# Hybrid stick-breaking and forgetting attention, then a PEER expert feed-forward layer

A Trainium2 kernel in Tile, and a series of changes to it. Each change is traced through the code, then its result is given.

The kernel projects 512 tokens plus 16 memory tokens, runs eight stick-breaking and eight softmax heads, merges them, adds the residual and selects experts by product keys. Nearly all large products use high and low F32R halves in three matmul passes accumulated in PSUM. Up to the main loop, PE and Pool keep code order while small generators are stepped from lanes between projection pieces. Expert activations for blocks 5 to 31 are computed early and parked in `a_scr`, and the gate matrix is parked in `g_scr`. The main loop then runs every engine in code order over "A" (compute), "R" (reload) and "V" (value) items, loading four items ahead, with tile dependencies and the slots of each tag ordering engines against each other.

## The inputs

The reference program's inputs, by name, type and shape:

~~~text
x: float32 [1, 512, 2048]
meta_tokens: float32 [16, 2048]
norm_mix: float32 [1, 2048]
w_in: float32 [1, 2048, 7176]
b_forget: float32 [1, 8]
fox_q_gain: float32 [1, 128]
fox_k_gain: float32 [1, 128]
sb_out_gain: float32 [1, 1024]
fox_out_gain: float32 [1, 1024]
w_out: float32 [1, 2048, 2048]
norm_ffn: float32 [1, 2048]
peer_w_query: float32 [1, 2048, 2048]
peer_sub_keys: float32 [1, 8, 2, 128, 128]
peer_u: float32 [1, 16384, 2048]
peer_v: float32 [1, 16384, 2048]
~~~

## The kernel

This version passes the check below. Parts that the changes do not touch are left out, as marked.

~~~python
import math
from contextlib import ExitStack
import concourse.bass as bass
import concourse.tile as tile
from concourse import mybir
from concourse.masks import make_identity
from concourse._compat import with_exitstack
F32 = mybir.dt.float32
F32R = mybir.dt.float32r
F16 = mybir.dt.float16
BF16 = mybir.dt.bfloat16
I32 = mybir.dt.int32
U32 = mybir.dt.uint32
AF = mybir.ActivationFunctionType
OP = mybir.AluOpType
AX = mybir.AxisListType
PSUM = bass.MemoryType.PSUM
DRAM = bass.MemoryType.DRAM
P = 128
T = 512
NM = 16
S = T + NM
D = 2048
KD = D // P
NH = 8
NTB = T // P
TOPK = 16
PH = 8
TD0 = 128
TD = T - TD0
NDB = TD // P
EPS = 1e-6
NEG = -1e30
H = D // 2
GB = 32
NGB = TD // GB
GSC = 2.0 ** 15
NPRE = 32
GWAIT = 16
JC = 4
LEAD = 4
class Lanes:
    def __init__(self):
        self.q = {}
    def add(self, lane, gen, wait, m=False):
        self.q.setdefault(lane, []).append([gen, wait, m])
    def busy(self, lane):
        return bool(self.q.get(lane))
    def _step(self, lane):
        t = self.q[lane][0]
        try:
            t[1], t[2] = next(t[0])
        except StopIteration:
            self.q[lane].pop(0)
            return True
        return False
# ... lines 57 to 69 left out
    def catch_up(self, lane, n):
        while len(self.q.get(lane, ())) > n:
            self._step(lane)
    def drain(self):
        while any(self.q.values()):
            for lane in list(self.q):
                if self.q[lane]:
                    self._step(lane)
@with_exitstack
def hymba_peer(ctx: ExitStack, tc: tile.TileContext, xT, w_in, w_fl, b_fg, g_mix, g_q, g_k, g_merge,
# ... lines 80 to 82 left out
    def pool(name, bufs=1, **kw):
        return tc.tile_pool(name=name, bufs=bufs, **kw)
# ... lines 85 to 90 left out
    g_scr = scr.tile([NGB, P, P, GB], F32, name="g_scr")
    a_scr = scr.tile([NPRE, P, TD], F32, name="a_scr")
    h_scr = scr.tile([T, D], F32, name="h_scr")
    nc.scalar.preload_act_table_set("natural_log_exp_and_others")
    ident = cst.tile([P, P], F32, name="ident")
    make_identity(nc, ident)
    identb = cst.tile([P, P], BF16, name="identb")
# ... lines 98 to 102 left out
    ones = cst.tile([P, P], F32, name="ones")
    nc.vector.memset(ones, 1.0)
    eps = cst.tile([P, 1], F32, name="eps")
    nc.vector.memset(eps, EPS)
    tmpc = tmpp.tile([P, P], F32, name="tmpc")
    nones = fc.tile([P, P], F32R, name="nones")
    nc.vector.memset(tmpc, -1.0)
    nc.vector.tensor_copy(nones, tmpc)
    ntri = fc.tile([P, P], F32R, name="ntri")
    tmpd = tmpp.tile([P, P], F32, name="tmpd")
# ... lines 113 to 115 left out
    msb = fc.tile([P, 2 * P], BF16, name="msb")
# ... lines 117 to 119 left out
    mfx = fc.tile([P, P], BF16, name="mfx")
# ... lines 121 to 123 left out
    sel = fc.tile([NH, NH], F32R, name="sel")
    self32 = tmpp.tile([NH, NH], F32, name="self32")
    nc.vector.memset(self32, -1.0)
    nc.gpsimd.affine_select(self32, self32, pattern=[[-1, NH]], compare_op=OP.is_equal, fill=0.0,
                            base=0, channel_multiplier=1)
    nc.vector.tensor_copy(sel, self32)
    iota16 = cst.tile([P, TOPK], F32, name="iota16")
    nc.gpsimd.iota(iota16, pattern=[[1, TOPK]], base=0, channel_multiplier=0,
                   allow_small_or_imprecise_dtypes=True)
    iotar = tmpp.tile([P, P], F32, name="iotar")
    nc.gpsimd.iota(iotar, pattern=[[1, P]], base=0, channel_multiplier=0,
                   allow_small_or_imprecise_dtypes=True)
    iotah = cst.tile([P, P], F16, name="iotah")
    nc.vector.tensor_copy(iotah, iotar)
    tmp.close()
    gmix = cst.tile([P, KD], F32, name="gmix")
    nc.sync.dma_start(gmix, g_mix)
    gffn = cst.tile([P, KD], F32, name="gffn")
    nc.sync.dma_start(gffn, g_ffn)
    gmer = cst.tile([P, KD], F32, name="gmer")
    nc.sync.dma_start(gmer, g_merge)
    gq = cst.tile([P, 1], F32, name="gq")
    nc.sync.dma_start(gq, g_q)
    gqs = cst.tile([P, 1], F32, name="gqs")
    scale = 1.0 / math.sqrt(P)
    nc.vector.tensor_scalar(gqs, gq, scale, None, op0=OP.mult)
    gk = cst.tile([P, 1], F32, name="gk")
    nc.sync.dma_start(gk, g_k)
    bfg = cst.tile([NH, 1], F32, name="bfg")
    nc.sync.dma_start(bfg, b_fg)
    def rsqrt(pl, ss, n, shape, tag):
        def tl(n):
            if callable(pl):
                return pl(shape, F32, n + tag)
            return pl.tile(shape, F32, name=n + tag, tag=n, bufs=1)
        va = tl("rs_v")
        nc.scalar.activation(va, ss, AF.Identity, bias=eps[:shape[0]], scale=1.0 / n)
        y = tl("rs_y")
        t = tl("rs_t")
        nc.scalar.activation(t, va, AF.Ln)
        nc.scalar.activation(y, t, AF.Exp, scale=-0.5)
        nc.vector.tensor_tensor(t, y, y, op=OP.mult)
        nc.vector.scalar_tensor_tensor(t, va, -0.5, t, op0=OP.mult, op1=OP.mult)
        nc.vector.scalar_tensor_tensor(y, t, 1.5, y, op0=OP.add, op1=OP.mult)
        return y
    def split(hi, lo, src, lo_eng=None):
        nc.scalar.copy(hi, src)
        (lo_eng or nc.vector).tensor_tensor(lo, src, hi.bitcast(F32), op=OP.subtract)
    lanes = Lanes()
    ordered = {mybir.EngineType.PE, mybir.EngineType.Pool}
    psfx = ExitStack()
    mnx = ExitStack()
    mnx.enter_context(tc.manual_schedule(engines=ordered))
    psF = psfx.enter_context(pool("psF", 1, space=PSUM))
    def pj(name):
        return psF.tile([P, 512], F32, name=name, tag="pj", bufs=4)
    def pmisc(name):
        return psF.tile([P, 512], F32, name=name, tag="m", bufs=1)
    def project(wsrc, hh, hl, ranges, nm, lo_eng=None, ps=None, hfs=(0, 1)):
        ps = ps or [pj(f"pj_{nm}_{i}") for i in range(len(ranges))]
        for hf in hfs:
            wr = wp.tile([P, KD // 2, P], F32, name=f"wr_{nm}_{hf}", tag="wr", bufs=2)
            nc.sync.dma_start(wr, wsrc[:, hf * 8:hf * 8 + 8, :])
            for qd in range(2):
                wh = wp.tile([P, 4, P], F32R, name=f"wh_{nm}_{hf}{qd}", tag="wh", bufs=4)
                wl = wp.tile([P, 4, P], F32R, name=f"wl_{nm}_{hf}{qd}", tag="wl", bufs=4)
                split(wh, wl, wr[:, qd * 4:qd * 4 + 4, :], lo_eng)
                for kk in range(4):
                    k = hf * 8 + qd * 4 + kk
                    for n, (wt, ht) in enumerate(((wh, hh), (wh, hl), (wl, hh))):
                        for i, (lo, hi) in enumerate(ranges):
                            nc.tensor.matmul(ps[i][:, :hi - lo], wt[:, kk, :], ht[k][:, lo:hi],
                                             start=(k == 0 and n == 0), stop=(k == KD - 1 and n == 2))
                lanes.piece()
        return ps
    with ExitStack() as fctx:
        rawx = ExitStack()
        raw = rawx.enter_context(pool("raw", 16))
        KV = [(0, 264), (264, 528)]
        QR = [(NM, S)]
        raws = [None] * 16
        with ExitStack() as actx:
            at = actx.enter_context(pool("at", 2))
            qk = actx.enter_context(pool("qk", 1))
            def t2(shape, dtype, name):
                return at.tile(shape, dtype, name=name, tag="t2", bufs=15)
            hh, hl = [], []
            flr = raw.tile([P, KD, NH], F32, name="flr", tag="raw")
            nc.sync.dma_start(flr, w_fl)
            flh = raw.tile([P, KD, NH], F32R, name="flh", tag="raw")
            fll = raw.tile([P, KD, NH], F32R, name="fll", tag="raw")
            split(flh, fll, flr)
            ssq = raw.tile([P, S], F32, name="ssq", tag="raw")
            rstd = raw.tile([P, S], F32, name="rstd", tag="rstd", bufs=1)
            fps = [pj(f"pfl{i}") for i in range(2)]
            q0 = pj("pq0")
            wq0 = {}
            for k in range(KD):
                if k % 8 == 0:
                    wr = wp.tile([P, KD // 2, P], F32, name=f"wr_q0_{k}", tag="wr", bufs=2)
                x = raw.tile([P, S], F32, name=f"xr{k}", tag="raw")
                nc.sync.dma_start(x, xT[:, k, :])
                if k % 8 == 0:
                    nc.sync.dma_start(wr, w_in[0][:, k:k + 8, :])
                if k % 4 == 0:
                    wh = wp.tile([P, 4, P], F32R, name=f"wh_q0_{k}", tag="wh", bufs=4)
                    wl = wp.tile([P, 4, P], F32R, name=f"wl_q0_{k}", tag="wl", bufs=4)
                    split(wh, wl, wr[:, k % 8:k % 8 + 4, :])
                sq = t2([P, S], F32, f"sq{k}")
                nc.scalar.activation(sq, x, AF.Square)
                if k == 0:
                    nc.gpsimd.tensor_copy(ssq, sq)
                else:
                    nc.gpsimd.tensor_tensor(ssq, ssq, sq, op=OP.add)
                xg = t2([P, S], F32, f"xg{k}")
                nc.vector.tensor_scalar(xg, x, gmix[:, k:k + 1], None, op0=OP.mult)
                a = big.tile([P, S], F32R, name=f"hh{k}", tag="hh")
                b = big.tile([P, S], F32R, name=f"hl{k}", tag="hl")
                split(a, b, xg)
                hh.append(a)
                hl.append(b)
                for n, (wt, ft, ht) in enumerate(((wh, flh, a), (wh, flh, b), (wl, fll, a))):
                    se = dict(start=(k == 0 and n == 0), stop=(k == KD - 1 and n == 2))
                    nc.tensor.matmul(q0, wt[:, k % 4, :], ht[:, NM:], **se)
                    for i, (lo, hi) in enumerate(KV):
                        nc.tensor.matmul(fps[i][:NH, :264], ft[:, k, :], ht[:, lo:hi], **se)
            for i, (lo, hi) in enumerate(KV):
                pm = pmisc(f"pss{i}")
                nc.tensor.matmul(pm[:, :264], ones, ssq[:, lo:hi], start=True, stop=True)
                y = rsqrt(t2, pm[:, :264], D, [P, 264], f"n{i}")
                nc.vector.tensor_copy(rstd[:, lo:hi], y)
            fb_ = raw.tile([NH, S], F32, name="fb", tag="raw")
            for i, (lo, hi) in enumerate(KV):
                nc.vector.tensor_tensor(fb_[:, lo:hi], fps[i][:NH, :264], rstd[:NH, lo:hi], op=OP.mult)
            nc.scalar.activation(fb_, fb_, AF.Identity, bias=bfg)
            fa_ = raw.tile([NH, S], F32, name="fa", tag="raw")
            nc.scalar.activation(fa_, fb_, AF.Abs)
            nc.scalar.activation(fa_, fa_, AF.Exp, scale=-1.0)
            nc.scalar.activation(fa_, fa_, AF.Ln, bias=1.0)
            nc.vector.scalar_tensor_tensor(fa_, fb_, 0.0, fa_, op0=OP.min, op1=OP.subtract)
            nc.vector.memset(fb_, 1.0)
            fc_ = raw.tile([NH, S], F32, name="fc", tag="raw")
            nc.vector.tensor_tensor_scan(fc_, fb_, fa_, 0.0, op0=OP.mult, op1=OP.add)
            fch = qk.tile([NH, S], F32R, name="fch")
            fcl = qk.tile([NH, S], F32R, name="fcl")
            split(fch, fcl, fc_)
            ssg = [raw.tile([P, T], F32, name=f"ssg{i}", tag="ssm", bufs=2) for i in range(2)]
            def qk_tiles(h):
                r = {}
                for nm, w in (("q", T), ("k", S)):
                    r[nm + "h"] = at.tile([P, w], F32R, name=f"{nm}h{h}", tag=nm + "h")
                    r[nm + "l"] = at.tile([P, w], F32R, name=f"{nm}l{h}", tag=nm + "l")
                return r
# ... lines 277 to 280 left out
                def g():
                    pm = pmisc(f"pv{c}").rearrange("p (b d) -> p b d", d=P)
                    for b in range(4):
                        nc.tensor.transpose(pm[:, b, :], vt[:, NM + b * P:NM + b * P + P], ident)
                    split(vh[:, :4, :], vl[:, :4, :], pm)
                    yield 1, True
                    pm = pmisc(f"pvm{c}")
                    nc.tensor.transpose(pm[:NM, :P], vt[:, :NM], ident)
                    split(vh[:NM, 4, :], vl[:NM, 4, :], pm[:NM, :P])
                return g()
            def v_tiles(c):
                lanes.catch_up("att", 1)
                return (at.tile([P, 5, P], F32R, name=f"vh{c}", tag="vh"),
                        at.tile([P, 5, P], F32R, name=f"vl{c}", tag="vl"))
            def finish_head(c, po):
                r = raw.tile([P, T], F32, name=f"o{c}", tag="raw")
# ... lines 297 to 301 left out
                else:
                    sq = t2([P, T], F32, f"osq{c}")
                    nc.gpsimd.tensor_tensor(sq, r, r, op=OP.mult)
                    nc.gpsimd.tensor_tensor(sg, sg, sq, op=OP.add)
            def pass3(ah, al, bh, bl):
                return ((ah, bh), (ah, bl), (al, bh))
            units = [(P, 512, [(2, 0, 256), (3, 256, 256)]), (P, 384, [(1, 0, 128)]),
                     (P, 512, [(0, 0, 0)]), (NM, 512, [(4, 0, 0)])]
            def sb_att(c, q, vh, vl):
                zs, sps, wts = {}, {}, {}
                po = []
                def zmm(ui):
                    rows, w, blks = units[ui]
                    z = zs[ui] = psZ.tile([P, 512], F32, name=f"z{c}_{ui}", tag="z")
                    for bi, (b, off, t0) in enumerate(blks):
                        ks = slice(NM + b * P, NM + b * P + P) if b < 4 else slice(0, NM)
                        n = T - t0
                        for pi, (kk, qq) in enumerate(pass3(q["kh"], q["kl"], q["qh"], q["ql"])):
                            nc.tensor.matmul(z[:rows, off:off + n], kk[:, ks], qq[:, t0:],
                                             start=(bi == 0 and pi == 0), stop=(pi == 2),
                                             skip_group_check=bi > 0)
                        if b < 4:
                            mw = 256 if b == 3 else 128
                            nc.tensor.matmul(z[:, off:off + mw], identb, msb[:, 256 - mw:],
                                             start=False, stop=True, skip_group_check=True)
                    a = t2([P, 512], F32, f"a{c}_{ui}")
                    nc.scalar.activation(a[:rows, :w], z[:rows, :w], AF.Abs)
                    nc.scalar.activation(a[:rows, :w], a[:rows, :w], AF.Exp, scale=-1.0)
                    nc.scalar.activation(a[:rows, :w], a[:rows, :w], AF.Ln, bias=1.0)
                    nc.vector.scalar_tensor_tensor(a[:rows, :w], z[:rows, :w], 0.0, a[:rows, :w],
                                                   op0=OP.max, op1=OP.add)
                    sh = t2([P, 512], F32R, f"sh{c}_{ui}")
                    sl = t2([P, 512], F32R, f"sl{c}_{ui}")
                    split(sh[:rows, :w], sl[:rows, :w], a[:rows, :w])
                    sps[ui] = [(sh, sl, off, t0) for b, off, t0 in blks]
                def summ(ui):
                    rows, w, blks = units[ui]
                    z = zs[ui]
                    later = [x for y in range(ui) for x in sps[y]]
                    for bi, (b, off, t0) in enumerate(blks):
                        n = T - t0
                        sh, sl = sps[ui][bi][:2]
                        for s_h, s_l, so, st0 in later + sps[ui][bi + 1:]:
                            for st in (s_h, s_l):
                                nc.tensor.matmul(z[:rows, off + st0 - t0:off + n], nones[:, :rows],
                                                 st[:, so:so + T - st0],
                                                 start=False, stop=True, skip_group_check=True)
                        for st in (sh, sl):
                            nc.tensor.matmul(z[:rows, off:off + n], ntri[:rows, :rows], st[:rows, off:off + n],
                                             start=False, stop=True, skip_group_check=True)
                    wt = t2([P, 512], F32, f"w{c}_{ui}")
                    nc.scalar.activation(wt[:rows, :w], z[:rows, :w], AF.Exp)
                    wh = t2([P, 512], F32R, f"wh{c}_{ui}")
                    wl = t2([P, 512], F32R, f"wl{c}_{ui}")
                    nc.vector.tensor_copy(wh[:rows, :w], wt[:rows, :w])
                    nc.vector.tensor_tensor(wl[:rows, :w], wt[:rows, :w], wh[:rows, :w].bitcast(F32),
                                            op=OP.subtract)
                    wts[ui] = wh, wl
                def av(ui):
                    rows, w, blks = units[ui]
                    if ui == 0:
                        po.append(psF.tile([P, 512], F32, name=f"po{c}", tag="o", bufs=1))
                    wh, wl = wts[ui]
                    for bi, (b, off, t0) in enumerate(blks):
                        n = T - t0
                        for pi, (vv, ww) in enumerate(pass3(vh[:rows, b, :], vl[:rows, b, :], wh, wl)):
                            f = ui == 0 and bi == 0 and pi == 0
                            nc.tensor.matmul(po[0][:, t0:], vv, ww[:rows, off:off + n],
                                             start=f, stop=True, skip_group_check=not f)
                zmm(0)
                zmm(1)
                yield 2, False
                summ(0)
                yield 1, False
                av(0)
                zmm(2)
                summ(1)
                yield 1, False
                av(1)
                zmm(3)
                yield 2, False
                summ(2)
                yield 1, False
                av(2)
                summ(3)
                yield 2, False
                av(3)
                finish_head(c, po[0])
            def sb_head(h):
                c = h
                q = qk_tiles(c)
                ps = project(w_in[h], hh, hl, QR, f"sq{h}") if h else [q0]
                x = t2([P, T], F32, f"xq{c}")
                nc.vector.scalar_tensor_tensor(x, ps[0], scale, rstd[:, NM:], op0=OP.mult, op1=OP.mult)
# ... lines 396 to 427 left out
            def fox_att(h, q, vh, vl):
                c = 8 + h
                pts = [[at.tile([P, T - b * P], F32R, name=f"p{x}{c}{b}", tag=f"p{x}{b}", bufs=1)
# ... lines 431 to 433 left out
                def zmm(tb):
                    wd = NM + P * (tb + 1)
                    rngs = [(0, wd)] if wd <= 512 else [(0, 272), (272, wd)]
                    zs = []
                    for ri, (lo, hi) in enumerate(rngs):
                        z = psZ.tile([P, 512], F32, name=f"fz{c}{tb}{ri}", tag="z")
                        zs.append(z)
                        for pi, (qq, kk) in enumerate(pass3(q["qh"], q["ql"], q["kh"], q["kl"])):
                            nc.tensor.matmul(z[:, :hi - lo], qq[:, tb * P:tb * P + P], kk[:, lo:hi],
                                             start=(pi == 0), stop=False)
                        for fi, ff in enumerate((fch, fcl)):
                            nc.tensor.matmul(z[:, :hi - lo], sel[:, h:h + 1].to_broadcast([NH, P]), ff[:, lo:hi],
                                             start=False, stop=(fi == 1))
                        if hi == wd:
                            nc.tensor.matmul(z[:, hi - lo - P:hi - lo], identb, mfx, start=False, stop=True,
                                             skip_group_check=True)
                    mx = at.tile([P, 4], F32, name=f"mx{c}{tb}", tag="mx", bufs=4)
                    for ri, (lo, hi) in enumerate(rngs):
                        nc.vector.reduce_max(mx[:, ri:ri + 1], zs[ri][:, :hi - lo], axis=AX.X)
                    if len(rngs) == 2:
                        nc.vector.tensor_tensor(mx[:, 0:1], mx[:, 0:1], mx[:, 1:2], op=OP.max)
                    nc.vector.tensor_scalar(mx[:, 2:3], mx[:, 0:1], -1.0, None, op0=OP.mult)
                    sm = at.tile([P, 4], F32, name=f"sm{c}{tb}", tag="sm", bufs=4)
                    pn = pns[tb] = t2([P, S], F32, f"pn{c}{tb}")
                    for ri, (lo, hi) in enumerate(rngs):
                        nc.scalar.activation(pn[:, lo:hi], zs[ri][:, :hi - lo], AF.Exp, bias=mx[:, 2:3],
                                             accum_out=sm[:, ri:ri + 1])
                    if len(rngs) == 2:
                        nc.vector.tensor_tensor(sm[:, 0:1], sm[:, 0:1], sm[:, 1:2], op=OP.add)
                    nc.vector.reciprocal(sm[:, 2:3], sm[:, 0:1])
                    nc.vector.tensor_scalar(pn[:, :wd], pn[:, :wd], sm[:, 2:3], None, op0=OP.mult)
                def tr(tb):
                    pn = pns[tb]
                    pm = pmisc(f"pt{c}{tb}") if tb < 3 else psZ.tile([P, 512], F32, name=f"pt{c}{tb}", tag="z")
                    for b in range(tb + 1):
                        nc.tensor.transpose(pm[:, b * P:b * P + P], pn[:, NM + b * P:NM + b * P + P], ident)
                    for b in range(tb + 1):
                        o = (tb - b) * P
                        split(pts[0][b][:, o:o + P], pts[1][b][:, o:o + P], pm[:, b * P:b * P + P])
# ... lines 473 to 489 left out
                po = psF.tile([P, 512], F32, name=f"po{c}", tag="o", bufs=1)
# ... lines 491 to 508 left out
            def gate(h, ge):
                ps = project(w_in[48 + h], hh, hl, QR, f"fg{h}")
                nc.vector.tensor_tensor(ge, ps[0], rstd[:, NM:], op=OP.mult)
                nc.scalar.activation(ge, ge, AF.Exp, scale=-1.0)
                nc.vector.tensor_scalar(ge, ge, 1.0, None, op0=OP.add)
                nc.vector.reciprocal(ge, ge)
                nc.gpsimd.tensor_tensor(raws[8 + h], raws[8 + h], ge, op=OP.mult)
# ... lines 516 to 524 left out
        hbn = pr.tile([P, D], F32, name="hbn")
        acc = pr.tile([P, D], F32, name="acc")
        g0 = pr.tile([P, P], F32, name="g0")
        dots = pr.tile([P, 2, PH, TOPK], F32, name="dots")
        coef = pr.tile([P, PH, TOPK], F32, name="coef")
        idx0 = pr.tile([P, P], I32, name="idx0")
        bh, bl = [], []
        with ExitStack() as mctx:
# ... lines 533 to 535 left out
            def merge(i):
                ps = psF.tile([P, 512], F32, name=f"pgs{i}", tag="o", bufs=1)
                nc.tensor.matmul(ps, ones, ssg[i], start=True, stop=True)
                rs = rsqrt(mt, ps, NH * P, [P, T], f"g{i}")
                for h in range(NH):
                    c = i * 8 + h
                    m = mt.tile([P, T], F32, name=f"mx{c}", tag="mx", bufs=2)
                    nc.vector.scalar_tensor_tensor(m, raws[c], gmer[:, c:c + 1], rs, op0=OP.mult, op1=OP.mult)
                    mh[c] = mg.tile([P, T], F32R, name=f"mh{c}", tag="mh")
                    ml[c] = raw.tile([P, T], F32R, name=f"ml{c}", tag="raw")
# ... lines 546 to 548 left out
            for h in range(4, NH):
                gate(h, mt.tile([P, T], F32, name=f"ge{h}", tag="ge"))
# ... lines 551 to 553 left out
            ss2 = mt.tile([P, T], F32, name="ss2", bufs=1)
            def residual(c, ps):
                x = mt.tile([P, T], F32, name=f"xres{c}", tag="mx", bufs=2)
                nc.sync.dma_start(x, xT[:, c, NM:])
                r = mt.tile([P, T], F32, name=f"h2_{c}", tag="h2")
                nc.vector.tensor_tensor(r, ps[0], x, op=OP.add)
                hg = mt.tile([P, T], F32, name=f"hg{c}", tag="hg", bufs=1)
                nc.vector.tensor_scalar(hg, r, gffn[:, c:c + 1], None, op0=OP.mult)
                a = big.tile([P, T], F32R, name=f"bh{c}", tag="hh")
                b = big.tile([P, T], F32R, name=f"bl{c}", tag="hl")
                split(a, b, hg)
                bh.append(a)
                bl.append(b)
                if c == 0:
                    nc.gpsimd.tensor_tensor(ss2, r, r, op=OP.mult)
                else:
                    sq = mt.tile([P, T], F32, name=f"s2q{c}", tag="ge")
                    nc.gpsimd.tensor_tensor(sq, r, r, op=OP.mult)
                    nc.gpsimd.tensor_tensor(ss2, ss2, sq, op=OP.add)
                def g():
                    pm = pmisc(f"ph{c}")
                    for b in range(NTB):
                        nc.tensor.transpose(pm[:, b * P:b * P + P], r[:, b * P:b * P + P], ident)
                    hn = mt.tile([P, T], F32, name=f"hn{c}", tag="hn", bufs=1)
                    nc.scalar.copy(hn, pm)
                    nc.sync.dma_start(h_scr.rearrange("(b p) (c d) -> c p b d", p=P, d=P)[c],
                                      hn.rearrange("p (b d) -> p b d", d=P))
                    yield 1, True
                    pm = pmisc(f"phg{c}")
                    nc.tensor.transpose(pm[:, :P], hg[:, :P], ident)
                    nc.scalar.copy(hbn[:, c * P:c * P + P], pm[:, :P])
                lanes.add("misc", g(), 1, True)
            first = [project(w_out[c], mh, ml, [(0, T)], f"wo{c}", hfs=(0,)) for c in range(3)]
            for c in range(KD):
                ps = project(w_out[c], mh, ml, [(0, T)], f"wo{c}", ps=first[c] if c < 3 else None,
                             hfs=(1,) if c < 3 else (0, 1))
                residual(c, ps)
            lanes.drain()
            ssf = big.tile([P, T], F32, name="ssf", tag="ssf", bufs=1)
            nc.gpsimd.tensor_copy(ssf, ss2)
        rawx.close()
        hbd = ctx.enter_context(pool("hbd", 1, side="right"))
        dh = [hbd.tile([P, TD], F32R, name=f"dh{k}") for k in range(KD)]
        dl = [hbd.tile([P, TD], F32R, name=f"dl{k}") for k in range(KD)]
        rtx = ExitStack()
        rtp = rtx.enter_context(pool("rtp", 1, side="right"))
        rt = [rtp.tile([P, 4, P], F32, name=f"rt{b}") for b in range(NDB)]
        res = rtp.tile([P, NTB, 3, P], F32, name="res")
        nc.sync.dma_start(acc, h_scr[:P, :])
        with ExitStack() as qctx:
            qp = qctx.enter_context(pool("qp", 2))
            rcol = qp.tile([P, NTB], F32, name="rcol", bufs=1)
            def norm2():
                ps = psF.tile([P, 512], F32, name="ps2", tag="o", bufs=1)
                nc.tensor.matmul(ps, ones, ssf, start=True, stop=True)
                rsf = rsqrt(lambda sh, dt, n: qp.tile(sh, dt, name=n, **(
# ... lines 610 to 616 left out
                for k in range(KD):
                    yield 3, False
                    x = qp.tile([P, TD], F32, name=f"hd{k}", tag="hd")
# ... lines 620 to 624 left out
            def topk(h, sc):
                v1 = qp.tile([P, NTB, 2, TOPK], F32, name=f"v1_{h}", tag="v1")
                i1 = qp.tile([P, NTB, 2, TOPK], U32, name=f"i1_{h}", tag="i1")
# ... lines 628 to 638 left out
                cd = qp.tile([P, NTB, TOPK, TOPK], F32, name=f"cd_{h}", tag="cd", bufs=1)
                bv = qp.tile([P, NTB, TOPK], F32, name=f"bv_{h}", tag="bv")
                bj = qp.tile([P, NTB, TOPK], U32, name=f"bj_{h}", tag="bj")
# ... lines 642 to 655 left out
                ab = qp.tile([P, 2, NTB * TOPK], U32, name=f"ab_{h}", tag="ab")
# ... lines 657 to 659 left out
                abf = qp.tile([P, 2, NTB * TOPK], F32, name=f"abf_{h}", tag="abf")
                nc.vector.tensor_copy(abf, ab)
                i1f = qp.tile([P, NTB, 2, TOPK], F32, name=f"i1f_{h}", tag="i1f")
                nc.vector.tensor_copy(i1f, i1)
                hs = slice(h * TOPK, h * TOPK + TOPK)
                for p in range(2):
                    oh = qp.tile([P, NTB * TOPK, TOPK], F32, name=f"oh_{h}{p}", tag="oh")
# ... lines 667 to 674 left out
                gx = qp.tile([P, NTB, TOPK], F32, name=f"gx_{h}", tag="gx")
                nc.vector.tensor_tensor(gx, bv, bv[:, :, 0:1].to_broadcast([P, NTB, TOPK]), op=OP.subtract)
                nc.scalar.activation(gx, gx, AF.Exp)
                gs = qp.tile([P, 2, NTB], F32, name=f"gs_{h}", tag="gs")
# ... lines 679 to 682 left out
            def score(c, qt, key, scs):
                z = psZ.tile([P, 512], F32, name=f"zs{c}", tag="z")
                for b in range(NTB):
                    nc.tensor.matmul(z[:, b * P:b * P + P], qt[:, b * P:b * P + P], key, start=True, stop=True)
                sc = qp.tile([P, NTB, P], F32, name=f"sc{c}", tag="sc", bufs=3)
                for b in range(NTB):
                    nc.scalar.activation(sc[:, b, :], z[:, b * P:b * P + P], AF.Copy, scale=rcol[:, b:b + 1])
                scs.append(sc)
                if len(scs) == 2:
                    topk(c // 2, scs)
                return
                yield
            for h in range(PH):
                scs = []
                for p in range(2):
                    c = 2 * h + p
                    key = qp.tile([P, P], F32, name=f"key{c}", tag="key")
                    nc.sync.dma_start(key, keysT[:, c, :])
                    ps = project(w_q[c], bh, bl, [(0, T)], f"wq{c}", nc.gpsimd)
                    qt = qp.tile([P, T], F32, name=f"qt{c}", tag="qt")
                    nc.scalar.copy(qt, ps[0])
                    lanes.add("misc", score(c, qt, key, scs), 1)
            lanes.drain()
    bigx.close()
    order = [(x, h * TOPK + i) for h in range(PH) for x in range(2) for i in range(TOPK)]
    rows = {}
    def fetch(n):
        if n < len(order):
            x, s = order[n]
            r = rows[n] = gt.tile([P, D], F32, name=f"gr{x}_{s}", tag="gr")
            nc.gpsimd.indirect_dma_start(
                out=r, out_offset=None, in_=(u, v)[x],
                in_offset=bass.IndirectOffsetOnAxis(ap=idx0[:, s:s + 1], axis=0))
    def consume(n):
# ... lines 717 to 736 left out
    done = [0, 0.0]
    def advance(n):
        done[1] += n
        want = min(nwork, int(nwork * done[1] / (0.985 * (2 * P + 2 * (P - NPRE)))))
        while done[0] < want:
            consume(done[0])
            done[0] += 1
    dn = ctx.enter_context(pool("dn", 1))
    vs = ctx.enter_context(pool("vs", 2))
    def dense_a(j):
        ps = psZ.tile([P, 512], F32, name=f"pa{j}", tag="z")
        project(uT[j], dh, dl, [(0, TD)], f"u{j}", nc.gpsimd, ps=[ps])
        g = dn.tile([P, TD], F32, name=f"ga{j}", tag="ga", bufs=2)
        nc.scalar.activation(g, ps[:, :TD], AF.Gelu)
        return g
    gpl = rtx.enter_context(pool("gpl", 1, side="right"))
    def slots():
        nc.vector.scalar_tensor_tensor(idx0, res[:, 0, 0, :], float(P), res[:, 0, 1, :],
                                       op0=OP.mult, op1=OP.add)
        nc.vector.tensor_copy(g0, res[:, 0, 2, :])
        for b in range(NDB):
            pm = pmisc(f"prt{b}")
            for j in range(3):
                nc.tensor.transpose(pm[:, j * P:j * P + P], res[:, b + 1, j, :], ident)
            nc.vector.tensor_copy(rt[b][:, 0:2, :].rearrange("p a b -> p (a b)"), pm[:, :2 * P])
            g16 = gpl.tile([P, P], F16, name=f"g16_{b}", tag="g16")
            nc.scalar.activation(g16, pm[:, 2 * P:3 * P], AF.Copy, scale=GSC)
            nc.vector.tensor_copy(rt[b][:, 2, :], g16)
            nc.vector.scalar_tensor_tensor(rt[b][:, 3, :], pm[:, 2 * P:3 * P], GSC, rt[b][:, 2, :],
                                           op0=OP.mult, op1=OP.subtract)
            yield 1, True
        for blk in range(NGB):
            st = gpl.tile([P, P, GB], F32, name=f"stg{blk}", tag="stg", bufs=2)
            for q4 in range(GB // 4):
                ohs = []
                for q in range(4):
                    t = blk * GB + q4 * 4 + q
                    b, c = divmod(t, P)
                    oi = gpl.tile([P, P], F16, name=f"oi{t}", tag="oi", bufs=8)
                    nc.vector.tensor_scalar(oi, iotah, rt[b][:, 0, c:c + 1], None, op0=OP.is_equal)
                    oj = gpl.tile([P, 2, P], F16, name=f"oj{t}", tag="oj", bufs=8)
                    for x in range(2):
                        nc.vector.tensor_scalar(oj[:, x, :], iotah, rt[b][:, 1, c:c + 1],
                                                rt[b][:, 2 + x, c:c + 1], op0=OP.is_equal, op1=OP.mult)
                    ohs.append((oi, oj))
                yield 1, False
                pg = pj(f"pg{blk}_{q4}")
                for q, (oi, oj) in enumerate(ohs):
                    for x in range(2):
                        f = q == 0 and x == 0
                        nc.tensor.matmul(pg[:, q * P:q * P + P], oi, oj[:, x, :], start=f,
                                         stop=True, skip_group_check=not f)
                nc.scalar.activation(st.rearrange("p j t -> p t j")[:, q4 * 4:q4 * 4 + 4, :],
                                     pg.rearrange("p (t j) -> p t j", j=P), AF.Copy, scale=1.0 / GSC)
            nc.sync.dma_start(g_scr[blk], st)
    lanes.add("g", slots(), GWAIT, True)
    for j in range(LEAD + 1, NPRE):
        nc.sync.dma_start(a_scr[j], dense_a(j))
    lanes.drain()
    mnx.close()
    rtx.close()
    psfx.close()
    psO = ctx.enter_context(pool("psO", 1, space=PSUM))
    vp = ctx.enter_context(pool("vp", 2, side="right"))
    gt = ctx.enter_context(pool("gt", 3))
    accd = [vp.tile([P, D], F32, name=f"accd{b}", bufs=1) for b in range(NDB)]
    g_view = g_scr.rearrange("b i j t -> i b j t")
    v_view = v.rearrange("(i j) d -> j i d", j=P)
    items = [("A", j) for j in range(LEAD + 1)]
    for c in range(P // JC):
        for half in range(2):
            for jj in range(JC):
                if jj % 2 == 0:
                    ja = c * JC + half * 2 + jj // 2 + LEAD
                    if LEAD < ja < P:
                        items.append(("A" if ja >= NPRE else "R", ja))
                items.append(("V", c * JC + jj, half))
    g4, ga, wu, wv, pp, po = {}, {}, {}, {}, {}, {}
    def kind(t):
        return items[t][0] if 0 <= t < len(items) else ""
    def load(t):
        if t >= len(items):
            return
        k, j = items[t][:2]
        if k != "V":
            if k == "R":
                ga[j] = dn.tile([P, TD], F32, name=f"gb{j}", tag="gb", bufs=2)
                nc.sync.dma_start(ga[j], a_scr[j])
            else:
                wu[j] = [wp.tile([P, KD // 2, P], F32, name=f"wr_u{j}_{x}", tag="wr", bufs=2) for x in range(2)]
                for x in range(2):
                    nc.sync.dma_start(wu[j][x], uT[j][:, x * 8:x * 8 + 8, :])
        else:
            half = items[t][2]
            wv[j, half] = vs.tile([P, H], F32, name=f"vr{half}_{j}", tag="vr", bufs=3)
            nc.sync.dma_start(wv[j, half], v_view[j][:, half * H:half * H + H])
    def load_g(t):
        if kind(t) and kind(t) in "AR" and items[t][1] % 4 == 0:
            j = items[t][1]
            g4[j // 4] = vs.tile([P, NGB, 4, GB], F32, name=f"g4_{j}", tag="g4")
            nc.sync.dma_start(g4[j // 4], g_view[:, :, j:j + 4, :])
    def split_u(j):
        r = []
        for x in range(4):
            wh = wp.tile([P, 4, P], F32R, name=f"wh_u{j}_{x}", tag="wh", bufs=4)
            wl = wp.tile([P, 4, P], F32R, name=f"wl_u{j}_{x}", tag="wl", bufs=4)
            split(wh, wl, wu[j][x // 2][:, x % 2 * 4:x % 2 * 4 + 4, :], nc.gpsimd)
            r.append((wh, wl))
        wu[j] = r
    def split_v(j, half, eng):
        r = []
        for n in range(2):
            vh = vs.tile([P, 512], F32R, name=f"vh{half}{n}_{j}", tag="vh", bufs=4)
            vl = vs.tile([P, 512], F32R, name=f"vl{half}{n}_{j}", tag="vl", bufs=4)
            split(vh, vl, wv[j, half][:, n * 512:n * 512 + 512], eng)
            r.append((vh, vl))
        wv[j, half] = r
    def mm_u(j):
        ps = ga[j] = psZ.tile([P, 512], F32, name=f"pa{j}", tag="z")
        for k in range(KD):
            wh, wl = wu[j][k // 4]
            for n, (wt, ht) in enumerate(((wh, dh), (wh, dl), (wl, dh))):
                nc.tensor.matmul(ps[:, :TD], wt[:, k % 4, :], ht[k], start=(k == 0 and n == 0),
                                 stop=(k == KD - 1 and n == 2))
        del wu[j]
    def mm_v(j, half):
        jj = j % JC
        if jj == 0:
            po["now"] = [[psO.tile([P, 512], F32, name=f"pv{j}{half}{n}{b}", tag=f"pv{n}{b}")
                          for b in range(NDB)] for n in range(2)]
        ph, pl_ = pp[j]
        for n in range(2):
            vh, vl = wv[j, half][n]
            for b in range(NDB):
                bs = slice(b * P, b * P + P)
                for pi, (a, w) in enumerate(((ph, vh), (ph, vl), (pl_, vh))):
                    nc.tensor.matmul(po["now"][n][b], a[:, bs], w, start=(jj == 0 and pi == 0),
                                     stop=(jj == JC - 1 and pi == 2))
        del wv[j, half]
    def add_up(j, half):
        c = j // JC
        for n in range(2):
            for b in range(NDB):
                lo = half * H + n * 512
                a = accd[b][:, lo:lo + 512]
                nc.vector.tensor_tensor(a, a, po["now"][n][b], op=OP.add)
                if c == P // JC - 1:
                    nc.sync.dma_start(out[TD0 + b * P:TD0 + b * P + P, lo:lo + 512], a)
    def main_loop():
        load(0)
        load(1)
        load(2)
        load_g(0)
        load(3)
        for b in range(NDB):
            nc.sync.dma_start(accd[b], h_scr[TD0 + b * P:TD0 + b * P + P, :])
        for t in range(2):
            split_u(items[t][1])
        for t in range(len(items) + 1):
            load_g(t + 3)
            load(t + 4)
            prev = items[t - 1] if t else ("",)
            if prev[0] == "V" and prev[1] % JC == JC - 1:
                add_up(*prev[1:])
            if prev[0] == "A":
                g = dn.tile([P, TD], F32, name=f"ga{prev[1]}", tag="ga", bufs=2)
                nc.scalar.activation(g, ga[prev[1]][:, :TD], AF.Gelu)
                ga[prev[1]] = g
            if kind(t + 1) == "V":
                split_v(*items[t + 1][1:], nc.gpsimd if items[t + 1][1] + LEAD < NPRE else None)
            if prev[0] and prev[0] in "AR":
                j = prev[1]
                g = ga.pop(j)
                gv = g.rearrange("p (b t) -> p b t", t=GB)
                nc.vector.tensor_tensor(gv, gv, g4[j // 4][:, :, j % 4, :], op=OP.mult)
                ph = vp.tile([P, TD], F32R, name=f"ph{j}", tag="ph", bufs=LEAD + JC - 1)
                pl_ = vp.tile([P, TD], F32R, name=f"pl{j}", tag="pl", bufs=LEAD + JC - 1)
                nc.scalar.copy(ph, g)
                pp[j] = ph, pl_
            if t < len(items):
                advance({"A": 2, "V": 1, "R": 0}[kind(t)] if t > LEAD else 0)
            if prev[0] and prev[0] in "AR":
                nc.vector.tensor_tensor(pl_, g, ph.bitcast(F32), op=OP.subtract)
            if kind(t + 2) == "A":
                split_u(items[t + 2][1])
            if kind(t) == "A":
                mm_u(items[t][1])
            elif kind(t) == "V":
                mm_v(*items[t][1:])
    with tc.manual_schedule():
        main_loop()
        while done[0] < nwork:
            consume(done[0])
            done[0] += 1
        nc.sync.dma_start(out[:P, :], acc)
def arrays_of(i):
    import numpy as np
# ... lines 934 to 954 left out
def kernel(**inputs):
# ... lines 956 to 961 left out
    for name, a in arrays.items():
        feeds[f"in_{name}_dram"] = a
        args[name] = nc.dram_tensor(f"in_{name}_dram", a.shape, mybir.dt.from_np(a.dtype),
                                    kind="ExternalInput").ap()
    args["out"] = nc.dram_tensor("out_0_dram", (T, D), F32, kind="ExternalOutput").ap()
# ... lines 967 to 971 left out
~~~

## The check

Each version is built for the chip and then run in the instruction-level simulator with its race detector on. The run must end, and the outputs must be finite and agree with the reference within bounds. A version can fail by a data race (a PSUM bank conflict among them), a semaphore race, a deadlock, NaN or inf, wrong values, a read of memory that it has not written, or a refusal by the build. The simulator fills memory that was never written with NaN and refuses most reads of bytes that still belong to an earlier tile. Tile gives a tile its slot at its first write; tiles of one tag take their slots in the order in which the code first writes them, while other ready work may be reordered; a deadlock over slots is found when the kernel is built.

## Change 1, to the kernel above

~~~diff
--- before.py
+++ after.py
@@ -247,8 +247,11 @@
                     nc.tensor.matmul(q0, wt[:, k % 4, :], ht[:, NM:], **se)
                     for i, (lo, hi) in enumerate(KV):
                         nc.tensor.matmul(fps[i][:NH, :264], ft[:, k, :], ht[:, lo:hi], **se)
+            for t, src in ((gq, g_q), (gk, g_k), (bfg, b_fg), (gmer, g_merge), (gffn, g_ffn)):
+                nc.sync.dma_start(t, src)
+            nc.vector.tensor_scalar(gqs, gq, scale, None, op0=OP.mult)
             for i, (lo, hi) in enumerate(KV):
-                pm = pmisc(f"pss{i}")
+                pm = pj(f"pss{i}")
                 nc.tensor.matmul(pm[:, :264], ones, ssq[:, lo:hi], start=True, stop=True)
                 y = rsqrt(t2, pm[:, :264], D, [P, 264], f"n{i}")
                 nc.vector.tensor_copy(rstd[:, lo:hi], y)
~~~

The change loads gq, gk, bfg, gmer and gffn a second time after the projection loop, recomputes gqs there, and takes the pss tiles from the pj tag instead of pmisc. Two things are to be checked: whether pss1 can get one of the four pj slots while fps and q0 are still held, and whether the repeated writes stay ordered against the earlier ones and every reader.

`pj` allocates from a tag with `bufs=4`. `fps` holds two slots and `q0` one, so `pss0` gets the fourth. Its only reader is the first step of `rsqrt`, `nc.scalar.activation(va, ss, AF.Identity, ...)`; every later step works on SBUF tiles. That activation needs no later PE instruction, so it frees the slot and `pss1` takes it while the other three stay held. Each tile is 512 fp32 values, one 2 KiB bank. The Trainium skill's page "PSUM — Partial Sum Buffer" states that a first matmul clears status bits in its own bank only, so the sums in `fps` and `q0` survive.

From the first loads to the second, the only reader of the five tiles is the first `tensor_scalar` into `gqs`. The second DMA into `gq` is ordered after it, and each second write after the first to its tile. Readers such as `bias=bfg`, `gmer[:, c:c + 1]` and `gffn[:, c:c + 1]` follow in the code and depend on the second write. The sources are inputs, so the values are equal.

Verdict: it passes the check.

Result: the version passed the check.

## Change 2, to the kernel above

~~~diff
--- before.py
+++ after.py
@@ -790,7 +790,7 @@
                                      pg.rearrange("p (t j) -> p t j", j=P), AF.Copy, scale=1.0 / GSC)
             nc.sync.dma_start(g_scr[blk], st)
     lanes.add("g", slots(), GWAIT, True)
-    for j in range(LEAD + 1, NPRE):
+    for j in range(NPRE - LEAD):
         nc.sync.dma_start(a_scr[j], dense_a(j))
     lanes.drain()
     mnx.close()
@@ -802,13 +802,13 @@
     accd = [vp.tile([P, D], F32, name=f"accd{b}", bufs=1) for b in range(NDB)]
     g_view = g_scr.rearrange("b i j t -> i b j t")
     v_view = v.rearrange("(i j) d -> j i d", j=P)
-    items = [("A", j) for j in range(LEAD + 1)]
+    items = [x for j in range(LEAD) for x in (("S", NPRE - LEAD + j), ("R", j))]
     for c in range(P // JC):
         for half in range(2):
             for jj in range(JC):
                 if jj % 2 == 0:
                     ja = c * JC + half * 2 + jj // 2 + LEAD
-                    if LEAD < ja < P:
+                    if ja < P:
                         items.append(("A" if ja >= NPRE else "R", ja))
                 items.append(("V", c * JC + jj, half))
     g4, ga, wu, wv, pp, po = {}, {}, {}, {}, {}, {}
@@ -819,6 +819,9 @@
             return
         k, j = items[t][:2]
         if k != "V":
+            if k != "S" and j % 4 == 0:
+                g4[j // 4] = vs.tile([P, NGB, 4, GB], F32, name=f"g4_{j}", tag="g4")
+                nc.sync.dma_start(g4[j // 4], g_view[:, :, j:j + 4, :])
             if k == "R":
                 ga[j] = dn.tile([P, TD], F32, name=f"gb{j}", tag="gb", bufs=2)
                 nc.sync.dma_start(ga[j], a_scr[j])
@@ -830,11 +833,6 @@
             half = items[t][2]
             wv[j, half] = vs.tile([P, H], F32, name=f"vr{half}_{j}", tag="vr", bufs=3)
             nc.sync.dma_start(wv[j, half], v_view[j][:, half * H:half * H + H])
-    def load_g(t):
-        if kind(t) and kind(t) in "AR" and items[t][1] % 4 == 0:
-            j = items[t][1]
-            g4[j // 4] = vs.tile([P, NGB, 4, GB], F32, name=f"g4_{j}", tag="g4")
-            nc.sync.dma_start(g4[j // 4], g_view[:, :, j:j + 4, :])
     def split_u(j):
         r = []
         for x in range(4):
@@ -883,22 +881,20 @@
                 if c == P // JC - 1:
                     nc.sync.dma_start(out[TD0 + b * P:TD0 + b * P + P, lo:lo + 512], a)
     def main_loop():
-        load(0)
-        load(1)
-        load(2)
-        load_g(0)
-        load(3)
-        for b in range(NDB):
-            nc.sync.dma_start(accd[b], h_scr[TD0 + b * P:TD0 + b * P + P, :])
+        for t in range(4):
+            load(t)
         for t in range(2):
-            split_u(items[t][1])
+            if kind(t) == "S":
+                split_u(items[t][1])
         for t in range(len(items) + 1):
-            load_g(t + 3)
             load(t + 4)
+            if t == 8:
+                for b in range(NDB):
+                    nc.sync.dma_start(accd[b], h_scr[TD0 + b * P:TD0 + b * P + P, :])
             prev = items[t - 1] if t else ("",)
             if prev[0] == "V" and prev[1] % JC == JC - 1:
                 add_up(*prev[1:])
-            if prev[0] == "A":
+            if prev[0] and prev[0] in "AS":
                 g = dn.tile([P, TD], F32, name=f"ga{prev[1]}", tag="ga", bufs=2)
                 nc.scalar.activation(g, ga[prev[1]][:, :TD], AF.Gelu)
                 ga[prev[1]] = g
@@ -914,12 +910,12 @@
                 nc.scalar.copy(ph, g)
                 pp[j] = ph, pl_
             if t < len(items):
-                advance({"A": 2, "V": 1, "R": 0}[kind(t)] if t > LEAD else 0)
+                advance({"A": 2, "V": 1, "R": 0, "S": 0}[kind(t)])
             if prev[0] and prev[0] in "AR":
                 nc.vector.tensor_tensor(pl_, g, ph.bitcast(F32), op=OP.subtract)
-            if kind(t + 2) == "A":
+            if kind(t + 2) and kind(t + 2) in "AS":
                 split_u(items[t + 2][1])
-            if kind(t) == "A":
+            if kind(t) and kind(t) in "AS":
                 mm_u(items[t][1])
             elif kind(t) == "V":
                 mm_v(*items[t][1:])
~~~

The change moves the last LEAD precomputed blocks into the main loop as "S" items, turns the leading "A" items into "R" loads, and folds load_g into load. Two things are to be checked: whether each g4 group is loaded and keeps its slot until its last multiply, and whether every a_scr row that an "R" item loads has been written before that load.

`vs = ctx.enter_context(pool("vs", 2))` gives `g4` two slots. The eight leading items are S28, R0, S29, R1, S30, R2, S31, R3; block n from 4 on stands at item 3n-4. `load` runs four items ahead, and `k != "S"` keeps S28 from loading a group. Group 2 is loaded at t=16, after block 3's multiply at t=8. For n of 3 or more, group n is loaded at t=12n-8 and group n-2 was last multiplied at t=12n-18. Every group has a slot and is loaded before its first multiply.

The only writer of `a_scr` is `nc.sync.dma_start(a_scr[j], dense_a(j))`, now over `range(NPRE - LEAD)`, which is rows 0 to 27. An "S" item goes through `mm_u` and Gelu into `g`, and `ga[prev[1]] = g` is the last thing done with it: the multiply branch takes only "AR", and no line stores the tile.

Blocks 28 to 31 are below `NPRE`, so they become "R" items. At t=76, `load(80)` replaces `ga[28]` and copies row 28 of `a_scr`, which nothing has written. The simulator's fill there is NaN.

Verdict: it produces NaN or inf.

Result: the version produced NaN or inf.

~~~text
NonfiniteError: a_scr_70 has 49152 nan elements, 100%
~~~

## Change 3, to the kernel above

~~~diff
--- before.py
+++ after.py
@@ -35,8 +35,8 @@
 GB = 32
 NGB = TD // GB
 GSC = 2.0 ** 15
-NPRE = 32
-GWAIT = 16
+NPRE = 30
+GWAIT = 15
 JC = 4
 LEAD = 4
 class Lanes:
@@ -746,7 +746,7 @@
     def dense_a(j):
         ps = psZ.tile([P, 512], F32, name=f"pa{j}", tag="z")
         project(uT[j], dh, dl, [(0, TD)], f"u{j}", nc.gpsimd, ps=[ps])
-        g = dn.tile([P, TD], F32, name=f"ga{j}", tag="ga", bufs=2)
+        g = dn.tile([P, TD], F32, name=f"ga{j}", tag="ga", bufs=3)
         nc.scalar.activation(g, ps[:, :TD], AF.Gelu)
         return g
     gpl = rtx.enter_context(pool("gpl", 1, side="right"))
@@ -790,7 +790,7 @@
                                      pg.rearrange("p (t j) -> p t j", j=P), AF.Copy, scale=1.0 / GSC)
             nc.sync.dma_start(g_scr[blk], st)
     lanes.add("g", slots(), GWAIT, True)
-    for j in range(LEAD + 1, NPRE):
+    for j in range(NPRE):
         nc.sync.dma_start(a_scr[j], dense_a(j))
     lanes.drain()
     mnx.close()
@@ -802,13 +802,13 @@
     accd = [vp.tile([P, D], F32, name=f"accd{b}", bufs=1) for b in range(NDB)]
     g_view = g_scr.rearrange("b i j t -> i b j t")
     v_view = v.rearrange("(i j) d -> j i d", j=P)
-    items = [("A", j) for j in range(LEAD + 1)]
+    items = [("R", j) for j in range(LEAD)]
     for c in range(P // JC):
         for half in range(2):
             for jj in range(JC):
                 if jj % 2 == 0:
                     ja = c * JC + half * 2 + jj // 2 + LEAD
-                    if LEAD < ja < P:
+                    if ja < P:
                         items.append(("A" if ja >= NPRE else "R", ja))
                 items.append(("V", c * JC + jj, half))
     g4, ga, wu, wv, pp, po = {}, {}, {}, {}, {}, {}
@@ -819,8 +819,11 @@
             return
         k, j = items[t][:2]
         if k != "V":
+            if j % 4 == 0:
+                g4[j // 4] = vs.tile([P, NGB, 4, GB], F32, name=f"g4_{j}", tag="g4")
+                nc.sync.dma_start(g4[j // 4], g_view[:, :, j:j + 4, :])
             if k == "R":
-                ga[j] = dn.tile([P, TD], F32, name=f"gb{j}", tag="gb", bufs=2)
+                ga[j] = dn.tile([P, TD], F32, name=f"gb{j}", tag="ga", bufs=3)
                 nc.sync.dma_start(ga[j], a_scr[j])
             else:
                 wu[j] = [wp.tile([P, KD // 2, P], F32, name=f"wr_u{j}_{x}", tag="wr", bufs=2) for x in range(2)]
@@ -830,11 +833,6 @@
             half = items[t][2]
             wv[j, half] = vs.tile([P, H], F32, name=f"vr{half}_{j}", tag="vr", bufs=3)
             nc.sync.dma_start(wv[j, half], v_view[j][:, half * H:half * H + H])
-    def load_g(t):
-        if kind(t) and kind(t) in "AR" and items[t][1] % 4 == 0:
-            j = items[t][1]
-            g4[j // 4] = vs.tile([P, NGB, 4, GB], F32, name=f"g4_{j}", tag="g4")
-            nc.sync.dma_start(g4[j // 4], g_view[:, :, j:j + 4, :])
     def split_u(j):
         r = []
         for x in range(4):
@@ -883,28 +881,23 @@
                 if c == P // JC - 1:
                     nc.sync.dma_start(out[TD0 + b * P:TD0 + b * P + P, lo:lo + 512], a)
     def main_loop():
-        load(0)
-        load(1)
-        load(2)
-        load_g(0)
-        load(3)
-        for b in range(NDB):
-            nc.sync.dma_start(accd[b], h_scr[TD0 + b * P:TD0 + b * P + P, :])
-        for t in range(2):
-            split_u(items[t][1])
+        for t in range(4):
+            load(t)
         for t in range(len(items) + 1):
-            load_g(t + 3)
             load(t + 4)
+            if t == 8:
+                for b in range(NDB):
+                    nc.sync.dma_start(accd[b], h_scr[TD0 + b * P:TD0 + b * P + P, :])
             prev = items[t - 1] if t else ("",)
             if prev[0] == "V" and prev[1] % JC == JC - 1:
                 add_up(*prev[1:])
             if prev[0] == "A":
-                g = dn.tile([P, TD], F32, name=f"ga{prev[1]}", tag="ga", bufs=2)
+                g = dn.tile([P, TD], F32, name=f"ga{prev[1]}", tag="ga", bufs=3)
                 nc.scalar.activation(g, ga[prev[1]][:, :TD], AF.Gelu)
                 ga[prev[1]] = g
             if kind(t + 1) == "V":
                 split_v(*items[t + 1][1:], nc.gpsimd if items[t + 1][1] + LEAD < NPRE else None)
-            if prev[0] and prev[0] in "AR":
+            if prev[0] in "AR" and prev[0]:
                 j = prev[1]
                 g = ga.pop(j)
                 gv = g.rearrange("p (b t) -> p b t", t=GB)
@@ -914,8 +907,8 @@
                 nc.scalar.copy(ph, g)
                 pp[j] = ph, pl_
             if t < len(items):
-                advance({"A": 2, "V": 1, "R": 0}[kind(t)] if t > LEAD else 0)
-            if prev[0] and prev[0] in "AR":
+                advance({"A": 2, "V": 1, "R": 0}[kind(t)])
+            if prev[0] in "AR" and prev[0]:
                 nc.vector.tensor_tensor(pl_, g, ph.bitcast(F32), op=OP.subtract)
             if kind(t + 2) == "A":
                 split_u(items[t + 2][1])
~~~

The change precomputes all NPRE blocks, now 30, starts the main loop with "R" items, puts R loads and Gelu outputs on one ga tag of three buffers, and moves the g4 and accd loads. Two things are to be checked: whether each first write to a ga tile finds a slot that earlier work can free, and whether g4 and accd are loaded before their first use.

All three calls on tag `ga` say `bufs=3`. R0 to R3 are items 0 to 3, and block n from 4 on is item 3n-8, loaded at t=3n-12. `load(3)` waits for block 0, whose multiply, `ph` copy and `pl_` subtraction come at t=1. Block 4's load waits for block 1 at t=2, and block 5's for block 2 at t=3. Those readers need only DMAs issued earlier: the first `split_v` comes at t=4, and `advance` adds 0 for "R". From block 6 on, the slot wanted was read out before the load's iteration. Block 30, the first "A", runs Gelu at t=83 and takes block 27's slot, last read at t=74; each later Gelu follows the same spacing. No first write waits on work queued behind it on its own engine.

`load(0)` fetches group 0. Group 2 is loaded at t=12, after block 3's multiply at t=4; later groups n load at t=12n-12, with group n-2 finished at t=12n-22. Group n from 1 on is first multiplied at t=12n-7. `accd` is loaded at t=8; V3 is item 9, so `add_up` first reads it at t=10. `range(NPRE)` writes all 30 reloaded rows.

Verdict: it passes the check.

Result: the version passed the check.

## Change 4, on top of change 3

~~~diff
--- before.py
+++ after.py
@@ -35,8 +35,8 @@
 GB = 32
 NGB = TD // GB
 GSC = 2.0 ** 15
-NPRE = 30
-GWAIT = 15
+NPRE = 32
+GWAIT = 16
 JC = 4
 LEAD = 4
 class Lanes:
@@ -746,7 +746,7 @@
     def dense_a(j):
         ps = psZ.tile([P, 512], F32, name=f"pa{j}", tag="z")
         project(uT[j], dh, dl, [(0, TD)], f"u{j}", nc.gpsimd, ps=[ps])
-        g = dn.tile([P, TD], F32, name=f"ga{j}", tag="ga", bufs=3)
+        g = dn.tile([P, TD], F32, name=f"ga{j}", tag="ga", bufs=2)
         nc.scalar.activation(g, ps[:, :TD], AF.Gelu)
         return g
     gpl = rtx.enter_context(pool("gpl", 1, side="right"))
@@ -790,7 +790,7 @@
                                      pg.rearrange("p (t j) -> p t j", j=P), AF.Copy, scale=1.0 / GSC)
             nc.sync.dma_start(g_scr[blk], st)
     lanes.add("g", slots(), GWAIT, True)
-    for j in range(NPRE):
+    for j in range(NPRE - LEAD):
         nc.sync.dma_start(a_scr[j], dense_a(j))
     lanes.drain()
     mnx.close()
@@ -802,7 +802,7 @@
     accd = [vp.tile([P, D], F32, name=f"accd{b}", bufs=1) for b in range(NDB)]
     g_view = g_scr.rearrange("b i j t -> i b j t")
     v_view = v.rearrange("(i j) d -> j i d", j=P)
-    items = [("R", j) for j in range(LEAD)]
+    items = [x for j in range(LEAD) for x in (("S", NPRE - LEAD + j), ("R", j))]
     for c in range(P // JC):
         for half in range(2):
             for jj in range(JC):
@@ -819,11 +819,11 @@
             return
         k, j = items[t][:2]
         if k != "V":
-            if j % 4 == 0:
+            if k != "S" and j % 4 == 0:
                 g4[j // 4] = vs.tile([P, NGB, 4, GB], F32, name=f"g4_{j}", tag="g4")
                 nc.sync.dma_start(g4[j // 4], g_view[:, :, j:j + 4, :])
             if k == "R":
-                ga[j] = dn.tile([P, TD], F32, name=f"gb{j}", tag="ga", bufs=3)
+                ga[j] = dn.tile([P, TD], F32, name=f"gb{j}", tag="gb", bufs=2)
                 nc.sync.dma_start(ga[j], a_scr[j])
             else:
                 wu[j] = [wp.tile([P, KD // 2, P], F32, name=f"wr_u{j}_{x}", tag="wr", bufs=2) for x in range(2)]
@@ -883,6 +883,9 @@
     def main_loop():
         for t in range(4):
             load(t)
+        for t in range(2):
+            if kind(t) == "S":
+                split_u(items[t][1])
         for t in range(len(items) + 1):
             load(t + 4)
             if t == 8:
@@ -891,13 +894,15 @@
             prev = items[t - 1] if t else ("",)
             if prev[0] == "V" and prev[1] % JC == JC - 1:
                 add_up(*prev[1:])
-            if prev[0] == "A":
-                g = dn.tile([P, TD], F32, name=f"ga{prev[1]}", tag="ga", bufs=3)
+            if prev[0] and prev[0] in "AS":
+                g = dn.tile([P, TD], F32, name=f"ga{prev[1]}", tag="ga", bufs=2)
                 nc.scalar.activation(g, ga[prev[1]][:, :TD], AF.Gelu)
                 ga[prev[1]] = g
+            if prev[0] == "S":
+                nc.scalar.dma_start(a_scr[prev[1]], ga.pop(prev[1]))
             if kind(t + 1) == "V":
                 split_v(*items[t + 1][1:], nc.gpsimd if items[t + 1][1] + LEAD < NPRE else None)
-            if prev[0] in "AR" and prev[0]:
+            if prev[0] and prev[0] in "AR":
                 j = prev[1]
                 g = ga.pop(j)
                 gv = g.rearrange("p (b t) -> p b t", t=GB)
@@ -907,12 +912,12 @@
                 nc.scalar.copy(ph, g)
                 pp[j] = ph, pl_
             if t < len(items):
-                advance({"A": 2, "V": 1, "R": 0}[kind(t)])
-            if prev[0] in "AR" and prev[0]:
+                advance({"A": 2, "V": 1, "R": 0, "S": 0}[kind(t)])
+            if prev[0] and prev[0] in "AR":
                 nc.vector.tensor_tensor(pl_, g, ph.bitcast(F32), op=OP.subtract)
-            if kind(t + 2) == "A":
+            if kind(t + 2) and kind(t + 2) in "AS":
                 split_u(items[t + 2][1])
-            if kind(t) == "A":
+            if kind(t) and kind(t) in "AS":
                 mm_u(items[t][1])
             elif kind(t) == "V":
                 mm_v(*items[t][1:])
~~~

The change restores NPRE to 32, computes the last LEAD blocks in the main loop as "S" items stored to a_scr from the scalar queue, and separates the ga and gb tags again. Two things are to be checked: whether each "S" store to a_scr is complete before the "R" load of that row, and whether the ga, gb and wr slots free up in each engine's program order.

Items 0 to 7 are S28, R0, S29, R1, S30, R2, S31, R3, and block n from 4 on is item 3n-4. The scalar queue issues the four stores at t=1, 3, 5 and 7. Row 28 is loaded from the sync queue at t=76. The Trainium skill's page "DMA: Bandwidth & Descriptors" states that queue placement does not order two DMAs and the completion semaphore does; `a_scr` is a tracked tile, so the load waits on the store's completion. `range(NPRE - LEAD)` writes rows 0 to 27, so all 32 are covered.

On `ga`, with two slots, Gelu 30 at t=5 needs the slot of block 28, whose store ACT issued at t=1 right behind its Gelu. On `gb`, block 2's load at t=1 needs block 0's readers at t=2. Ahead of them ACT has `split_u(29)`, Gelu 28 and the store, all fed by loads that SP issued earlier. Blocks 3, 4 and 5 load at t=3, 4 and 7 and need the readers at t=4, 6 and 8, which are again fed by loads issued earlier. On `wr`, `load(2)` waits for `split_u(28)`, `load(4)` for `split_u(29)` and `load(6)` for `split_u(30)`. Each split reads weights loaded before that waiting DMA, and its `wh` slots are freed by the matmuls of the block computed before it, so no circle forms.

Verdict: it passes the check.

Result: the version passed the check.

## Change 5, on top of change 4

~~~diff
--- before.py
+++ after.py
@@ -746,7 +746,7 @@
     def dense_a(j):
         ps = psZ.tile([P, 512], F32, name=f"pa{j}", tag="z")
         project(uT[j], dh, dl, [(0, TD)], f"u{j}", nc.gpsimd, ps=[ps])
-        g = dn.tile([P, TD], F32, name=f"ga{j}", tag="ga", bufs=2)
+        g = dn.tile([P, TD], F32, name=f"ga{j}", tag="ga", bufs=3)
         nc.scalar.activation(g, ps[:, :TD], AF.Gelu)
         return g
     gpl = rtx.enter_context(pool("gpl", 1, side="right"))
@@ -823,7 +823,7 @@
                 g4[j // 4] = vs.tile([P, NGB, 4, GB], F32, name=f"g4_{j}", tag="g4")
                 nc.sync.dma_start(g4[j // 4], g_view[:, :, j:j + 4, :])
             if k == "R":
-                ga[j] = dn.tile([P, TD], F32, name=f"gb{j}", tag="gb", bufs=2)
+                ga[j] = dn.tile([P, TD], F32, name=f"gb{j}", tag="ga", bufs=3)
                 nc.sync.dma_start(ga[j], a_scr[j])
             else:
                 wu[j] = [wp.tile([P, KD // 2, P], F32, name=f"wr_u{j}_{x}", tag="wr", bufs=2) for x in range(2)]
@@ -895,11 +895,11 @@
             if prev[0] == "V" and prev[1] % JC == JC - 1:
                 add_up(*prev[1:])
             if prev[0] and prev[0] in "AS":
-                g = dn.tile([P, TD], F32, name=f"ga{prev[1]}", tag="ga", bufs=2)
+                g = dn.tile([P, TD], F32, name=f"ga{prev[1]}", tag="ga", bufs=3)
                 nc.scalar.activation(g, ga[prev[1]][:, :TD], AF.Gelu)
                 ga[prev[1]] = g
             if prev[0] == "S":
-                nc.scalar.dma_start(a_scr[prev[1]], ga.pop(prev[1]))
+                nc.sync.dma_start(a_scr[prev[1]], ga.pop(prev[1]))
             if kind(t + 1) == "V":
                 split_v(*items[t + 1][1:], nc.gpsimd if items[t + 1][1] + LEAD < NPRE else None)
             if prev[0] and prev[0] in "AR":
~~~

The change puts the "R" loads on the ga tag with the Gelu outputs, at three buffers, and issues the "S" stores to a_scr from the sync queue. Two things are to be checked: whether each "S" Gelu output gets a ga slot without waiting on later scalar work, and whether the a_scr stores, in sync-queue order, can issue and precede the "R" loads of their rows.

`ga` now has three slots for both "R" loads and Gelu outputs. The items begin S28, R0, S29, R1, S30, R2. Before the loop, `load(1)` writes `gb0` and `load(3)` writes `gb1`. At t=1, `load(t + 4)` is `load(5)`, which writes `gb2`; the Gelu of S28 stands further down the same iteration. First writes of a tag follow code order, so the three loads hold all three slots and `ga28` is the fourth.

The earliest release is `gb0`. Its readers come at t=2: the `g4` multiply on DVE, `nc.scalar.copy(ph, g)` on ACT and the `pl_` subtraction, which needs `ph`. `tc.manual_schedule()` keeps ACT in code order, so that copy stands behind the Gelu of t=1. The Gelu waits for `gb0`, `gb0` waits for the copy, and the copy waits for the Gelu. The readers of `gb1` and `gb2` come at t=4 and t=6, also behind it.

In sync-queue order the stores, at t=1, 3, 5 and 7, do precede the load of row 28 at t=76. The first of them needs the blocked Gelu's output, so SP stops there as well.

Verdict: it deadlocks.

Result: the version deadlocked.

~~~text
DeadlockException: Deadlock detected!
Tile ga28_17888 (needed by I-17889, InstActivation from kernel.py::899) is waiting for a slot of tag 'ga' of pool 'dn' (bufs=3); all of that tag's slots are held by gb0_17793, gb1_17799, gb2_17886.
If the tiles on a line above must be live at the same time, raise bufs= for their tag or give some of them another tag.
  line 965, in kernel: with tile.TileContext(nc) as tc:
~~~

## Change 6, on top of change 4

~~~diff
--- before.py
+++ after.py
@@ -746,7 +746,7 @@
     def dense_a(j):
         ps = psZ.tile([P, 512], F32, name=f"pa{j}", tag="z")
         project(uT[j], dh, dl, [(0, TD)], f"u{j}", nc.gpsimd, ps=[ps])
-        g = dn.tile([P, TD], F32, name=f"ga{j}", tag="ga", bufs=2)
+        g = dn.tile([P, TD], F32, name=f"ga{j}", tag="ga", bufs=3)
         nc.scalar.activation(g, ps[:, :TD], AF.Gelu)
         return g
     gpl = rtx.enter_context(pool("gpl", 1, side="right"))
@@ -823,7 +823,7 @@
                 g4[j // 4] = vs.tile([P, NGB, 4, GB], F32, name=f"g4_{j}", tag="g4")
                 nc.sync.dma_start(g4[j // 4], g_view[:, :, j:j + 4, :])
             if k == "R":
-                ga[j] = dn.tile([P, TD], F32, name=f"gb{j}", tag="gb", bufs=2)
+                ga[j] = dn.tile([P, TD], F32, name=f"gb{j}", tag="ga", bufs=3)
                 nc.sync.dma_start(ga[j], a_scr[j])
             else:
                 wu[j] = [wp.tile([P, KD // 2, P], F32, name=f"wr_u{j}_{x}", tag="wr", bufs=2) for x in range(2)]
@@ -895,7 +895,7 @@
             if prev[0] == "V" and prev[1] % JC == JC - 1:
                 add_up(*prev[1:])
             if prev[0] and prev[0] in "AS":
-                g = dn.tile([P, TD], F32, name=f"ga{prev[1]}", tag="ga", bufs=2)
+                g = dn.tile([P, TD], F32, name=f"ga{prev[1]}", tag="ga", bufs=3)
                 nc.scalar.activation(g, ga[prev[1]][:, :TD], AF.Gelu)
                 ga[prev[1]] = g
             if prev[0] == "S":
~~~

The change puts the "R" loads on the ga tag with the Gelu outputs and gives that tag three buffers, leaving the "S" stores on the scalar queue. Two things are to be checked: whether the a_scr store of each "S" block completes before its "R" load, and whether every ga tile's first write finds a slot whose release does not depend on instructions queued behind that write.

The scalar queue issues the "S" stores at t=1, 3, 5 and 7. Block 28 as an "R" item is item 80, loaded at t=76, and the dependency on `a_scr` makes that load wait for the completed store. This place holds by itself.

The `ga` tag has `bufs=3`, and its first writes go in code order. `load(1)` and `load(3)` before the loop write `gb0` and `gb1`, and `load(5)`, at the top of t=1, writes `gb2`. The Gelu of S28 later in t=1 wants a fourth slot for `ga28`. The first to come free is `gb0`, once t=2 has run its multiply, `nc.scalar.copy(ph, g)` and the `pl_` subtraction. ACT runs in code order, so this copy is queued behind the Gelu. The Gelu needs the slot of `gb0`, and that slot needs a copy that cannot pass the Gelu.

SP then runs into the same block. `load(6)` at t=2 wants two `wr` slots, both held by the weights of S30. They are freed by `split_u(30)` at t=2, whose `nc.scalar.copy(hi, src)` is also behind the Gelu.

Verdict: it deadlocks.

Result: the version deadlocked.

~~~text
DeadlockException: Deadlock detected!
Tile ga28_17888 (needed by I-17889, InstActivation from kernel.py::899) is waiting for a slot of tag 'ga' of pool 'dn' (bufs=3); all of that tag's slots are held by gb0_17793, gb1_17799, gb2_17886.
Tile wr_u31_0_17891 (needed by I-17893, InstDMACopy from kernel.py::831) is waiting for a slot of tag 'wr' of pool 'wp' (bufs=2); all of that tag's slots are held by wr_u30_0_17817, wr_u30_1_17818.
If the tiles on a line above must be live at the same time, raise bufs= for their tag or give some of them another tag.
  line 965, in kernel: with tile.TileContext(nc) as tc:
~~~
